# A change to a kernel

A Trainium2 kernel in raw Bass. Each change is traced through the code before it is run; then its result is given, and at the end why.

## The inputs

From the reference program:

~~~python
D_MODEL = 1024
BATCH = 1
SEQ = 256
DEPTH = 2
M_HEADS = 4
M_HEAD_DIM = 64
M_WIDTH = M_HEADS * M_HEAD_DIM
A_HEADS = 8
A_HEAD_DIM = 64
A_WIDTH = A_HEADS * A_HEAD_DIM
S_GROUPS = 16
S_GROUP_DIM = 16
S_WIDTH = S_GROUPS * S_GROUP_DIM
S_STATE = 64
D_MIX = M_WIDTH + A_WIDTH + S_WIDTH
CONV_K = 4
M_CHUNK = 64
MOBA_BLOCK = 256
MOBA_TOPK = 3
MOBA_QCHUNK = 32
ROPE_THETA = 500000.0
ROPE_DIM = A_HEAD_DIM // 4
N_GROUPS = 4
EXPERTS_PER_GROUP = 8
N_EXPERTS = N_GROUPS * EXPERTS_PER_GROUP
EXPERT_TOPK = 2
D_EXPERT = 512
DISPATCH_BLOCK = 128
EPS = 1e-6
COL_SIZES = [M_WIDTH, M_WIDTH, M_WIDTH, M_WIDTH, M_HEADS, M_HEADS,
             A_WIDTH, A_WIDTH, A_WIDTH,
             S_WIDTH]
D_IN = int(sum(COL_SIZES))
COL_SPLITS = [int(c) for c in np.cumsum(COL_SIZES)[:-1]]
kernel_name = "hymba_style_mlstm_moba_s5_hmoe"
F32 = jnp.float32
~~~

The reference program's inputs, by name, type and shape:

~~~text
x: float32 [1, 256, 1024]
norm1_g: float32 [2, 1024]
w_in: float32 [2, 1024, 2824]
m_bias_i: float32 [2, 4]
m_bias_f: float32 [2, 4]
m_conv_w: float32 [2, 4, 512]
m_conv_b: float32 [2, 512]
m_out_g: float32 [2, 4, 64]
a_q_g: float32 [2, 64]
a_k_g: float32 [2, 64]
a_out_g: float32 [2, 8, 64]
s_a_re: float32 [2, 16, 64]
s_a_im: float32 [2, 16, 64]
s_b_re: float32 [2, 16, 64, 16]
s_b_im: float32 [2, 16, 64, 16]
s_c_re: float32 [2, 16, 16, 64]
s_c_im: float32 [2, 16, 16, 64]
s_d: float32 [2, 16, 16]
s_log_dt: float32 [2, 16]
s_glu_w: float32 [2, 256, 256]
s_glu_b: float32 [2, 256]
s_out_g: float32 [2, 16, 16]
w_out: float32 [2, 1024, 1024]
norm2_g: float32 [2, 1024]
r_group_w: float32 [2, 1024, 4]
r_group_b: float32 [2, 4]
r_expert_w: float32 [2, 1024, 32]
r_expert_b: float32 [2, 32]
e_w_gate: float32 [2, 32, 1024, 512]
e_w_up: float32 [2, 32, 1024, 512]
e_w_down: float32 [2, 32, 512, 1024]
~~~

## The kernel

This version passes the check below. Parts that the changes do not touch are left out, as marked.

~~~python
import math
from contextlib import ExitStack
import numpy as np
import concourse.bass as bass
from concourse import mybir
L = 2
T = 256
D = 1024
P = 128
NT = T // P
KD = D // P
DIN = 2824
MH, AH, HD = 4, 8, 64
SG, SH, SS = 16, 16, 64
ST = SG * SS // P
NE, DE = 32, 512
KF = DE // P
UT = 32
PAIR = 2 * UT
NPAIR = NE // 2
MAXN = 32
NTILE = 9
TILE = 4096
EPS = 1e-6
NEG = -1e30
TURN = 6.283185
ROUND = 12582912.0
GRID = 3072.0
# ... lines 29 to 31 left out
ALU = mybir.AluOpType
ACT = mybir.ActivationFunctionType
X = mybir.AxisListType.X
C_IDENT = 0
C_MQK = 128
C_BEFORE = 256
C_ONES = 384
C_BLK = 512
C_CMASK = 640
C_T = 768
C_COS = C_T + T
C_SIN = C_COS + NT * 8
C_SEL = C_SIN + NT * 8
C_GID = C_SEL + MH * P
C_P = C_GID + NE
C_EPS = C_P + 1
C_MHALF = C_EPS + 1
NC = C_MHALF + 2
R_CW, R_CB, R_MG, R_AG, R_SG, R_SD, R_GB, R_LR, R_LI, R_DT = 0, 16, 20, 22, 26, 28, 30, 32, 40, 48
NR = 56
# ... lines 52 to 73 left out
def build(nc, out, consts, x, norm1_g, w_in, m_bias_i, m_bias_f, m_conv_w, m_conv_b, m_out_g, a_q_g, a_k_g, a_out_g,
          s_a_re, s_a_im, s_b_re, s_b_im, s_c_re, s_c_im, s_d, s_log_dt, s_glu_w, s_glu_b, s_out_g, w_out, norm2_g,
          r_group_w, r_group_b, r_expert_w, r_expert_b, e_w_gate, e_w_up, e_w_down):
    with ExitStack() as ctx:
        def sb(name, shape, dt=F32):
            return ctx.enter_context(nc.sbuf_tensor(name, shape, dt))
        def sem(name):
            return ctx.enter_context(nc.semaphore(name))
        ring = sb("ring", [P, NTILE, TILE])
        flat = ring[:, :, :].rearrange("p q n -> p (q n)")
        def over(tile, o, shape):
            n = math.prod(shape)
            names = " ".join(f"x{i}" for i in range(len(shape)))
            sizes = {f"x{i}": n for i, n in enumerate(shape)}
            return ring[:, tile, o:o + n].rearrange(f"p ({names}) -> p {names}", **sizes)
        cst = sb("cst", [P, NC])
        xres = sb("xres", [P, NT, D])
        xs = sb("xs", [P, NT, D])
        hT = sb("hT", [P, KD, T])
        mixT = sb("mixT", [P, KD, T])
# ... lines 94 to 99 left out
        gluw = sb("gluw", [P, 2, T])
        bc = sb("bc", [P, 2, 2, P])
        bi = sb("bi", [MH, 2])
        qk = over(8, 0, (NT, 2, 512))
        qkT = over(8, 2048, (2, 4, T))
        av = sb("av", [P, NT, 512])
        scr = sb("scr", [P, 1024])
        conv = over(7, 0, (4, T + 3))
        qkm = over(7, 1040, (4, T))
        vm = sb("vm", [P, NT, T])
        so = sb("so", [P, NT, T])
        tab = over(6, 0, (2, ST, T))
        uT = sb("uT", [P, 2, T])
        bT = sb("bT", [P, 4, P])
        cT = sb("cT", [P, 4, P])
        gr = over(7, 2064, (6, T))[0:MH]
        small = sb("small", [P, 202])
        ctl = sb("ctl", [1, 2 + 2 * NPAIR], I32)
        past = sb("past", [1, 2])
        idx = sb("idx", [P, 2, NT, 8], U32)
        gains = (mixT[:, 0:4, :].rearrange("p c t -> p (c t)"), av[:, :, :].rearrange("p a n -> p (a n)"))
# ... lines 121 to 131 left out
        xTe = work[:, 0:512].rearrange("p (k s) -> p k s", k=KD)
        Y = work[:, 512:1024]
# ... lines 134 to 136 left out
        hx = work[:, 1792:2048]
        hit = scr[:, 0:128].rearrange("p (j s) -> p j s", j=NT)
        hitw = scr[:, 128:384].rearrange("p (j h s) -> p j h s", j=NT, h=2)
        hit2 = scr[:, 384:640].rearrange("p (a j s) -> p a j s", a=2, j=NT)
        rt = so[:, :, :].rearrange("p j n -> p (j n)")
        rv = vm[:, :, :].rearrange("p j n -> p (j n)")
        PS = ctx.enter_context(nc.psum_tensor("PS", [P, 8, 512], F32))
        ident = cst[:, C_IDENT:C_IDENT + P]
# ... lines 145 to 148 left out
        s_gain = [sem(f"gain_in_{i + 1}") for i in range(2)]
        s_par = sem("small_weights_in")
        NPAR = 23
        s_win = [sem(f"w_in_{c}") for c in range(6)]
        s_wo = sem("w_out_in")
        s_tile = [sem(f"expert_tile_in_{t}") for t in range(NTILE)]
        s_pj = sem("projected")
# ... lines 156 to 244 left out
        s_xf = sem("x_final")
        s_out = sem("stored")
        s_hit0 = sem("first_hits_ready")
        s_hit = sem("pair_hits_ready")
        s_gath = sem("pair_gathered")
        s_xte = sem("pair_xT_ready")
        s_gd = sem("pair_gate_product")
        s_ud = sem("pair_up_product")
        s_dd = sem("pair_down_product")
        s_used = (s_gd, s_ud, s_dd)
# ... lines 255 to 262 left out
        s_moe = sem("moe_sums_ready")
        def sc(o, n=ST):
            return small[:, o:o + n]
        ss, rs = sc(0, 2), sc(2, 2)
# ... lines 267 to 286 left out
        sh = rt[:, 142:146].rearrange("p (a j) -> p a j", a=2)
# ... lines 288 to 300 left out
        C_NP, C_PASS = 1, 1 + NPAIR
# ... lines 302 to 306 left out
        we_v = [w.rearrange("l e (p k) f -> (l e) p (k f)", p=P) for w in (e_w_gate, e_w_up, e_w_down)]
        CH = [[(2568, 256), (1024, 8)], [(0, 512)], [(512, 512)], [(1032, 512)], [(1544, 512)], [(2056, 512)]]
        def wchunk(c):
            w = sum(n for _, n in CH[c])
            t = (3, 4, 5, 0, 1, 2)[c]
            return ring[:, t, 0:KD * w].rearrange("p (k n) -> p k n", k=KD)
        wout = flat[:, 3 * TILE:5 * TILE].rearrange("p (k n) -> p k n", k=KD)
        SLOT = (0, 6, 3)
        LOADS = (11, 11, 10)
        def at(ap, l):
            return ap[bass.ds(l, 1)]
        block = ctx.enter_context(nc.Block())
        def wait_apart(eng, s, value):
            if isinstance(value, int):
                eng.wait_ge(s, value)
                return
            value = eng.to_reg(value)
            eng.wait_ge(s_cst, 16)
            eng.wait_ge(s, value)
        QK_BANK = (1, 2, 3, 1)
        def unit(u):
            if u < 2:
                return 0, P, range(u, AH, 2)
            h0 = (0, 4, 1, 5)[u - 2]
            return 1, T, range(h0, h0 + 3, 2)
        def load_small(eng, l):
            eng.dma_start(gains[0], at(norm1_g, l)[0:1, :].broadcast_to([P, D])).then_inc(s_gain[0], 16)
            n = 0
            def par(dst, src):
                nonlocal n
                n += 1
                eng.dma_start(dst, src).then_inc(s_par, 16)
            def row(r, src, k):
                par(rows[r:r + k, :], src)
            row(R_LR, at(s_a_re, l).rearrange("l (i a) s -> (l i) (a s)", a=2), ST)
            row(R_LI, at(s_a_im, l).rearrange("l (i a) s -> (l i) (a s)", a=2), ST)
            par(ldt[:, 0:2], at(s_log_dt, l).rearrange("l (i a) -> (l i) a", a=2))
            row(R_CW, at(m_conv_w, l).rearrange("l j (c p) -> (l j c) p", p=P), 16)
            row(R_CB, at(m_conv_b, l).rearrange("l (c p) -> (l c) p", p=P), 4)
            row(R_MG, at(m_out_g, l).rearrange("l (c h) d -> (l c) (h d)", h=2), 2)
            row(R_AG, at(a_out_g, l).rearrange("l (c h) d -> (l c) (h d)", h=2), 4)
            row(R_SG, at(s_out_g, l).rearrange("l (c h) d -> (l c) (h d)", h=8), 2)
            row(R_SD, at(s_d, l).rearrange("l (c h) d -> (l c) (h d)", h=8), 2)
            row(R_GB, at(s_glu_b, l).rearrange("l (c p) -> (l c) p", p=P), 2)
            for r, (b, c) in enumerate(((s_b_re, s_c_re), (s_b_im, s_c_im))):
                par(bmat[:, r], at(b, l).rearrange("l (i a) s h -> (l a s) i h", a=2))
                par(cmat[:, r], at(c, l).rearrange("l (c g) h s -> (l g h) c s", c=2))
            par(gluw[:, :, :], at(s_glu_w, l).rearrange("l (c p) n -> (l p) c n", p=P))
            par(bi[:, 0:1], at(m_bias_i, l).rearrange("l h -> h l"))
            par(bi[:, 1:2], at(m_bias_f, l).rearrange("l h -> h l"))
            par(qkg[:, 0, :], at(a_q_g, l).broadcast_to([P, HD]))
            par(qkg[:, 1, :], at(a_k_g, l).broadcast_to([P, HD]))
            par(rw[:, :, 0:4], at(r_group_w, l).rearrange("l (p k) n -> (l p) k n", k=KD))
            par(rw[:, :, 4:36], at(r_expert_w, l).rearrange("l (p k) n -> (l p) k n", k=KD))
            par(rb[:, 0:4], at(r_group_b, l).broadcast_to([P, 4]))
            par(rb[:, 4:36], at(r_expert_b, l).broadcast_to([P, NE]))
            assert n == NPAR, n
        @block.sync
        def _(sp):
            def load_expert(l, e, m, kind):
                t = SLOT[m] + kind
                sp.dma_start(ring[:, t, :], we_v[kind][bass.ds(l * NE + e, 1)][0]).then_inc(s_tile[t], 16)
            def load_chunk(c, l):
                a = 0
                for c0, n in CH[c]:
                    sp.dma_start(wchunk(c)[:, :, a:a + n], at(win_v, l)[0, :, :, c0:c0 + n]).then_inc(s_win[c], 16)
                    a += n
            load_small(sp, 0)
            for c in range(6):
                load_chunk(c, 0)
            def layer(l, last):
                wait_apart(sp, s_pj, 12 * l + 4)
                sp.dma_start(wout, at(wo_v, l)[0]).then_inc(s_wo, 16)
                wait_apart(sp, s_pj, 12 * l + 6)
                load_expert(l, 2, 2, 2)
                for kind in range(3):
                    wait_apart(sp, s_pj, 12 * l + (8 + 2 * kind))
                    load_expert(l, 0, 0, kind)
                wait_apart(sp, s_mixm, l + 1)
                load_expert(l, 1, 1, 1)
                wait_apart(sp, s_xr, ST * l + ST)
                wait_apart(sp, s_xi, ST * l + ST)
                load_expert(l, 1, 1, 0)
                wait_apart(sp, s_onT, 2 * l + 2)
                load_expert(l, 1, 1, 2)
                wait_apart(sp, s_op, 2 * l + 2)
                load_expert(l, 2, 2, 0)
                load_expert(l, 2, 2, 1)
                wait_apart(sp, s_ctl, l + 1)
                if not last:
                    load_small(sp, l + 1)
                def passes_done(i):
                    return sp.value_load(ctl[0:1, bass.ds(i + (C_PASS + 1), 1)], min_val=1, max_val=L * MAXN)
                def next_expert(e, m, before):
                    done = passes_done(before)
                    for kind in range(3):
                        wait_apart(sp, s_used[kind], done)
                        load_expert(l, e, m, kind)
                with sp.Fori(0, 4) as i:
                    for m in range(6):
                        next_expert(i * 6 + (m + 3), m % 3, i * 3 + m // 2)
                for e in range(27, NE):
                    next_expert(e, e % 3, (e - 3) // 2)
                if not last:
                    for m, cs in ((2, (0, 1, 2)), (0, (3, 4, 5))):
                        done = passes_done(14 if m == 2 else 15)
                        for kind, c in enumerate(cs):
                            wait_apart(sp, s_used[kind], done)
                            load_chunk(c, l + 1)
            for l in range(L):
                layer(l, l == L - 1)
            sp.wait_ge(s_xf, L)
            sp.dma_start(out_v, xres[:, :, :]).then_inc(s_out, 16)
            sp.wait_ge(s_out, 16)
        def phases(eng, hf, tmp):
            r = slice(4 * hf, 4 * hf + 4)
            tt = cst[:, C_T:C_T + T].unsqueeze(1).broadcast_to([P, 4, T])
# ... lines 424 to 443 left out
        def _(pool):
            pool.wait_ge(s_cst, 16)
            def rsqrt_rows(n):
                pool.wait_ge(s_ss, n + 1)
                pool.tensor_tensor(rs, ss, cst[:, C_MHALF:C_MHALF + 2], ALU.pow).then_inc(s_rs, 1)
            for l in range(L):
                rsqrt_rows(2 * l)
                pool.wait_ge(s_phi, l + 1)
                phases(pool, 1, rnd).then_inc(s_frac, 1)
                def turn_in(i):
                    b = i % 2
                    pool.wait_ge(s_bu, ST * l + (i + 1))
                    if i >= 2:
                        pool.wait_ge(s_xr, ST * l + (i - 1))
                    pool.tensor_tensor(ptmp[:, 0, :], tab[:, 0, i, :], bu[:, b, 1, :], ALU.mult)
                    pool.tensor_tensor(ptmp[:, 1, :], tab[:, 1, i, :], bu[:, b, 0, :], ALU.mult)
                    pool.drain()
                    pool.tensor_tensor(zz[:, b, 1, :], ptmp[:, 0, :], ptmp[:, 1, :], ALU.subtract).then_inc(s_wi, 1)
                    pool.drain()
                def turn_out(i):
                    b = i % 2
                    pool.wait_ge(s_zi, ST * l + (i + 1))
                    pool.tensor_tensor(ptmp[:, 0, :], tab[:, 1, i, :], zz[:, b, 0, :], ALU.mult)
                    pool.tensor_tensor(ptmp[:, 1, :], tab[:, 0, i, :], zz[:, b, 1, :], ALU.mult)
                    pool.drain()
                    pool.tensor_tensor(bu[:, b, 1, :], ptmp[:, 0, :], ptmp[:, 1, :], ALU.add).then_inc(s_xi, 1)
                    pool.drain()
                pool.wait_ge(s_tab, 2 * l + 1)
                turn_in(0)
                for i in range(ST):
                    if i + 1 == ST // 2:
                        pool.wait_ge(s_tab, 2 * l + 2)
                    if i + 1 < ST:
                        turn_in(i + 1)
                    turn_out(i)
                wait_apart(pool, s_pv, 6 * l + 6)
                pool.dma_start(gains[1], at(norm2_g, l)[0:1, :].broadcast_to([P, D])).then_inc(s_gain[1], 16)
                rsqrt_rows(2 * l + 1)
        @block.scalar
        def _(act):
            def gathered(l, n):
                act.wait_ge(s_gath, n + l + 1)
                act.copy(xTe.rearrange("p k s -> p (k s)"), PS[:, 0, :]).then_inc(s_xte, 1)
            def one_pass(l, n):
                act.wait_ge(s_gd, n + 1)
                act.activation(es, PS[:, 1, 0:256], ACT.Exp, scale=-1.0).then_inc(s_eg, 1)
                gathered(l, n + 1)
                act.wait_ge(s_hps, n + 1)
                act.copy(hTe.rearrange("p c s -> p (c s)"), PS[:, 2, 256:512]).then_inc(s_hte, 1)
                act.wait_ge(s_dd, n + 1)
                act.copy(Y, PS[:, 3, :]).then_inc(s_ys, 1)
            def half_turned(n, j):
                for b in (1, 3):
                    act.wait_ge(s_xT, 8 * n + 4 * j + b + 1)
                    act.copy(hT[:, 2 * b:2 * b + 2, :].rearrange("p k t -> p (k t)"), PS[:, b, :]).then_inc(s_hTa, 1)
            act.dma_start(cst[:, :], consts).then_inc(s_cst, 16)
            act.dma_start(xres[:, :, :], x_v).then_inc(s_x, 16)
            act.wait_ge(s_cst, 16)
            for l in range(L):
                half_turned(l, 0)
                act.wait_ge(s_pc, l + 1)
                act.activation(dtc, pc[:, R_DT:R_DT + ST], ACT.Exp).then_inc(s_dt, 1)
                act.wait_ge(s_lr, l + 1)
                act.activation(mag, t0, ACT.Exp).then_inc(s_mag, 1)
                act.wait_ge(s_pj, 12 * l + 1)
                act.copy(uT[:, :, :].rearrange("p a n -> p (a n)"), PS[:, 0, :]).then_inc(s_uT, 1)
                act.wait_ge(s_cvz, l + 1)
                for c in range(2):
                    act.wait_ge(s_pj, 12 * l + (3 + c))
                    act.copy(conv[:, 2 * c:2 * c + 2, 3:T + 3],
                             PS[:, 2 + c, :].rearrange("p (a t) -> p a t", a=2)).then_inc(s_cv, 1)
                act.wait_ge(s_cTp, l + 1)
                act.copy(cT[:, :, :].rearrange("p a n -> p (a n)"), PS[:, 5, :]).then_inc(s_cT, 1)
                act.wait_ge(s_gf, l + 1)
                act.activation(gr[:, 2, :], gr[:, 1, :], ACT.Exp)
# ... lines 519 to 537 left out
                def rms(out_, in_, w):
                    act.activation(out_, in_, ACT.Ln, bias=eps, scale=1.0 / w)
                    act.drain()
                    return act.activation(out_, out_, ACT.Exp, scale=-0.5)
                def copy_bu(i):
                    act.wait_ge(s_bup, ST * l + (i + 1))
                    if i >= 2:
                        act.wait_ge(s_y, ST * l + (i - 1))
                    act.copy(bu[:, i % 2, :, :].rearrange("p c t -> p (c t)"), PS[:, 6, :]).then_inc(s_bu, 1)
# ... lines 547 to 596 left out
                act.activation(pex, pex, ACT.Exp).then_inc(s_rge, 1)
                act.wait_ge(s_rv, l + 1)
                act.activation(dif, dif, ACT.Exp).then_inc(s_rve, 1)
                wait_apart(act, s_ctl, l + 1)
                total = act.value_load(c_tot, min_val=NPAIR, max_val=MAXN - 1)
                p0 = act.value_load(c_p0, min_val=0, max_val=(L - 1) * (MAXN - 1))
                gathered(l, p0)
                with act.Fori(0, total) as q:
                    one_pass(l, p0 + q)
        @block.vector
        def _(dve):
            V = nc.vector
            V.memset(past[:, :], 0.0)
            V.drain()
            def norm_rows(n, l, gi):
# ... lines 612 to 616 left out
                dve.wait_ge(s_rs, 2 * l + (gi + 1))
                dve.wait_ge(s_gain[gi], 16 * l + 16)
                for j in range(NT):
                    last = V.scalar_tensor_tensor(xs[:, j, :], xres[:, j, :], rs[:, j:j + 1], gains[gi], ALU.mult, ALU.mult)
# ... lines 621 to 625 left out
            def hits(ready):
                for j in range(NT):
                    V.tensor_scalar(hit[:, j, :], iota, sh[:, 0, j:j + 1], None, ALU.is_equal)
                V.drain()
                for j in range(NT):
                    last = V.scalar_tensor_tensor(hit[:, j, :], iota, sh[:, 1, j:j + 1], hit[:, j, :], ALU.is_equal,
                                                  ALU.add)
                last.then_inc(ready, 1)
                V.drain()
                return V.tensor_scalar(sh, sh, -float(PAIR), None, ALU.add)
            def one_pass(l, n):
                for j in range(NT):
                    for a in range(2):
                        V.tensor_scalar(hit2[:, a, j, :], iota, sw[:, a, j:j + 1], wgt[:, j, a:a + 1], ALU.is_equal,
                                        ALU.mult)
                V.drain()
                for h in range(2):
                    last = V.tensor_tensor(hitw[:, :, h, :], hit2[:, 0], hit2[:, 1], ALU.add)
                last.then_inc(s_hw, 1)
                V.tensor_scalar(sw, sw, -float(PAIR), None, ALU.add)
                dve.wait_ge(s_gath, n + l + 1)
                hits(s_hit)
                dve.wait_ge(s_eg, n + 1)
                V.tensor_scalar(es, es, 1.0, None, ALU.add)
                V.drain()
                V.reciprocal(es, es)
                V.drain()
                V.tensor_tensor(es, es, PS[:, 1, 0:256], ALU.mult)
                V.drain()
                dve.wait_ge(s_ud, n + 1)
                V.tensor_tensor(hx, es, PS[:, 2, 0:256], ALU.mult).then_inc(s_h, 1)
                dve.wait_ge(s_wt, n + 1)
                V.tensor_copy(hitT.rearrange("p j t -> p (j t)"), PS[:, 1, 256:512]).then_inc(s_wpt, 1)
            def bcast(ap, n):
                return ap.unsqueeze(len(ap.shape)).broadcast_to(list(ap.shape) + [n])
            dve.wait_ge(s_cst, 16)
            dve.wait_ge(s_x, 16)
            for l in range(L):
                V.memset(conv[:, :, 0:3], 0.0).then_inc(s_cvz, 1)
                dve.wait_ge(s_par, l * (16 * NPAR) + 16 * NPAR)
                V.tensor_copy(ldt[:, 2:2 + P].rearrange("i (a s) -> i a s", a=2),
# ... lines 667 to 754 left out
                def turn_out(i):
                    b = i % 2
                    dve.wait_ge(s_wi, ST * l + (i + 1))
                    V.tensor_tensor_scan(zz[:, b, 1, :], mag[:, i:i + 1].broadcast_to([P, T]), zz[:, b, 1, :], 0.0,
                                         ALU.mult, ALU.add).then_inc(s_zi, 1)
                    V.drain()
                    V.tensor_tensor(va, tab[:, 0, i, :], zz[:, b, 0, :], ALU.mult)
                    V.tensor_tensor(vb, tab[:, 1, i, :], zz[:, b, 1, :], ALU.mult)
                    V.drain()
                    V.tensor_tensor(bu[:, b, 0, :], va, vb, ALU.subtract).then_inc(s_xr, 1)
                    V.drain()
# ... lines 766 to 879 left out
                def mix_m():
                    dve.wait_ge(s_hmT, l + 1)
                    for c in range(2):
                        last = V.tensor_scalar(mixT[:, c, :], PS[:, 0, T * c:T * c + T], pc[:, R_MG + c:R_MG + c + 1],
                                               None, ALU.mult)
                    last.then_inc(s_mixm, 1)
                def maxima(u):
                    j, w, hs = unit(u)
                    m = amx[:, j, hs.start:hs.stop:2]
                    dve.wait_ge(s_as, 6 * l + (u + 1))
                    V.tensor_reduce(m, PS[:, u % 2, :].rearrange("p (h k) -> p h k", k=w), X, ALU.max)
                    V.drain()
                    V.tensor_scalar(m, m, -0.125, None, ALU.mult).then_inc(s_mx, 1)
                def turned(u):
                    dve.wait_ge(s_pTp, 6 * l + (u + 1))
                    if u >= 2:
                        dve.wait_ge(s_pv, 6 * l + (u - 1))
                    V.tensor_copy(probT[:, u % 2, :], PS[:, 2 + u % 2, :]).then_inc(s_pT, 1)
# ... lines 898 to 1052 left out
                V.memset(hitT, 0.0)
                V.drain()
                V.tensor_copy(sw, sh)
                hits(s_hit0).then_inc(s_hit, 1)
                V.tensor_scalar(upr, pend[0:1, :], past[:, 0:1], None, ALU.add)
                V.tensor_copy(c_p0, past[:, 0:1])
                V.tensor_copy(c_tot, pend[0:1, NPAIR - 1:NPAIR])
                V.tensor_copy(ctl[:, C_NP:C_NP + NPAIR], npass[0:1, :])
                V.drain()
                V.tensor_copy(past[:, 0:1], upr[:, NPAIR - 1:NPAIR])
                V.tensor_copy(ctl[:, C_PASS + 1:C_PASS + 1 + NPAIR], upr).then_inc(s_ctl, 1)
                wait_apart(dve, s_ctl, l + 1)
                total = dve.value_load(c_tot, min_val=NPAIR, max_val=MAXN - 1)
                p0 = dve.value_load(c_p0, min_val=0, max_val=(L - 1) * (MAXN - 1))
                with dve.Fori(0, total) as q:
                    one_pass(l, p0 + q)
                dve.wait_ge(s_moe, l + 1)
                for j in range(NT):
                    last = V.tensor_tensor(xres[:, j, :], xres[:, j, :],
# ... lines 1072 to 1075 left out
        def _(pe):
            def turn_xs(l, gi):
                pe.wait_ge(s_xs, 2 * l + (gi + 1))
                for k in range(KD):
                    for j in range(NT):
                        o = (k % 2) * T + j * P
                        last = pe.transpose(PS[:, k // 2, o:o + P], xs[:, j, k::KD], ident)
                    if k % 2:
                        last.then_inc(s_xT, 1)
                pe.wait_ge(s_hTv, 4 * l + (2 * gi + 2))
                pe.wait_ge(s_hTa, 4 * l + (2 * gi + 2))
            def gather():
                for k in range(KD):
                    for j in range(NT):
                        last = pe.matmul(PS[:, 0, PAIR * k:PAIR * k + PAIR], xs[:, j, k::KD], hit[:, j, :],
                                         start=j == 0, stop=j == NT - 1)
                last.then_inc(s_gath, 1)
            def combine(n, last_pass):
                pe.wait_ge(s_ys, n + 1)
                for j in range(NT):
                    for h in range(2):
                        r = slice(64 * h, 64 * h + 64)
                        last = pe.matmul(PS[:, 4 + 2 * j + h, :], hitT[r, j, :], Y[r, :], start=False, stop=last_pass)
                return last
            def one_pass(l, n, i, i3):
                slots = [SLOT[(2 * i + u) % 3] for u in range(2)]
                loads = [l * (16 * LOADS[(2 * i + u) % 3]) + i3 * 32 + 16 * ((2 * i + u) // 3 + 1) for u in range(2)]
                def arrived(kind):
                    for u in range(2):
                        wait_apart(pe, s_tile[slots[u] + kind], loads[u])
                def in_product(kind, bank):
                    arrived(kind)
                    w = [ring[:, slots[u] + kind, :].rearrange("p (k n c) -> p k n c", k=KD, c=KF) for u in range(2)]
                    for k in range(KD):
                        for h in range(2):
                            for u in range(2):
                                o = 64 * h + UT * u
                                last = pe.matmul(PS[o:o + UT, bank, 0:256], xTe[:, k, UT * u:UT * u + UT],
                                                 w[u][:, k, :, 2 * h:2 * h + 2], start=k == 0, stop=k == KD - 1)
                    last.then_inc(s_used[kind], 1)
                pe.wait_ge(s_xte, n + l + 1)
                in_product(0, 1)
                combine(n, False)
                in_product(1, 2)
                pe.wait_ge(s_hit, n + l + 2)
                gather()
                pe.wait_ge(s_h, n + 1)
                for c in range(2):
                    last = pe.transpose(PS[:, 2, T + P * c:T + P * c + P], hx[:, c::2], ident)
                last.then_inc(s_hps, 1)
                pe.wait_ge(s_hw, n + 1)
                for j in range(NT):
                    last = pe.transpose(PS[:, 1, T + P * j:T + P * j + P],
                                        hitw[:, j, :, :].rearrange("p h s -> p (h s)"), ident)
                last.then_inc(s_wt, 1)
                arrived(2)
                pe.wait_ge(s_hte, n + 1)
                w = [ring[:, slots[u] + 2, :].rearrange("p (k n) -> p k n", k=KF) for u in range(2)]
                for c in range(KF):
                    for h in range(2):
                        for u in range(2):
                            o = 64 * h + UT * u
                            hc = 64 * (c // 2) + UT * u
                            last = pe.matmul(PS[o:o + UT, 3, :], hTe[:, c % 2, hc:hc + UT],
                                             w[u][:, c, 512 * h:512 * h + 512], start=c == 0, stop=c == KF - 1)
                last.then_inc(s_dd, 1)
                pe.wait_ge(s_wpt, n + 1)
            pe.sem_inc(s_ys, 1)
            pe.wait_ge(s_cst, 16)
            for l in range(L):
                wait_apart(pe, s_par, l * (16 * NPAR) + 16 * NPAR)
                wait_apart(pe, s_xs, 2 * l + 1)
                pe.transpose(PS[:, 4, 0:R_DT], rows[:, :], ident[0:R_DT, 0:R_DT])
                wait_apart(pe, s_dr, l + 1)
                pe.transpose(PS[:, 4, R_DT:NR], ldt[:, 2:2 + P], ident[0:ST, 0:ST]).then_inc(s_pcp, 1)
                turn_xs(l, 0)
                def by_feature(job, bank, half, c, col, m, o=0):
                    for k in range(KD):
                        last = pe.matmul(PS[o:o + m, bank, T * half:T * half + T], wchunk(c)[:, k, col:col + m],
                                         hT[:, k, :], start=k == 0, stop=k == KD - 1)
                    if job:
                        last.then_inc(s_pj, 1)
                def by_token(j, bank, c):
                    for k in range(KD):
                        last = pe.matmul(PS[:, bank, :], hT[:, k, P * j:P * j + P], wchunk(c)[:, k, 0:512],
                                         start=k == 0, stop=k == KD - 1)
                    last.then_inc(s_pj, 1)
                pe.wait_ge(s_win[0], 32 * l + 32)
                by_feature(0, 0, 0, 0, 0, P)
# ... lines 1165 to 1194 left out
                def decay(h):
                    if h == 0:
                        pe.wait_ge(s_gT, l + 1)
                    else:
                        pe.wait_ge(s_de, MH * l + h)
                    for o, t0_, n in ((0, 0, T), (T, P, P)):
                        pe.matmul(PS[:, 4, o:o + n], cst[0:MH, C_SEL + P * h:C_SEL + P * h + P],
                                  gr[:, 5, t0_:t0_ + n], start=True, stop=False)
                        last = pe.matmul(PS[:, 4, o:o + P], mqk, ident, start=False, stop=True)
                    last.then_inc(s_dp, 1)
                def score(h):
                    r = slice(64 * (h % 2), 64 * (h % 2) + 64)
                    for o, s0, t0_, n in ((0, 0, 0, T), (T, P, P, P)):
                        last = pe.matmul(PS[:, 5, o:o + n], qkm[r, 2 + h // 2, s0:s0 + P], qkm[r, h // 2, t0_:t0_ + n],
                                         start=True, stop=True)
                    last.then_inc(s_sp, 1)
                def turn_b():
                    pe.wait_ge(s_bb, l + 1)
                    for i in range(4):
                        last = pe.transpose(PS[:, 6, P * i:P * i + P], scr[:, 512 + P * i:512 + P * i + P], ident)
                    last.then_inc(s_bTp, 1)
                def bu_product(i):
                    r = slice(32 * (i % 4), 32 * (i % 4) + 32)
                    if i == 0:
                        pe.wait_ge(s_bT, l + 1)
                    else:
                        pe.wait_ge(s_bu, ST * l + i)
                    for c in range(2):
                        last = pe.matmul(PS[:, 6, T * c:T * c + T], bT[r, 2 * c + i // 4, :], uT[r, i // 4, :],
                                         start=True, stop=True)
                    last.then_inc(s_bup, 1)
                def v_part(h):
                    j = h // 2
                    if h == 0:
                        pe.wait_ge(s_win[5], 16 * l + 16)
                    if h % 2 == 0:
                        pe.wait_ge(s_aq, 4 * l + (j + 1))
                    for k in range(4 * (h % 2), 4 * (h % 2) + 4):
                        last = pe.matmul(PS[:, 2 + j, :], hT[:, k, P * j:P * j + P], wchunk(5)[:, k, 0:512],
                                         start=k == 0, stop=k == KD - 1)
                    if h % 2 == 1:
                        last.then_inc(s_pj, 1)
                def y_product(i):
                    m = 32 * (i % 4)
                    pe.wait_ge(s_xr, ST * l + (i + 1))
                    pe.wait_ge(s_xi, ST * l + (i + 1))
                    for c in range(2):
                        last = pe.matmul(PS[m:m + 32, 7, T * (i // 4):T * (i // 4) + T], cT[:, 2 * c + i // 4, m:m + 32],
                                         bu[:, i % 2, c, :], start=c == 0, stop=c == 1)
                    last.then_inc(s_y, 1)
# ... lines 1245 to 1300 left out
                def turn_probs(u):
                    pe.wait_ge(s_pr, 6 * l + (u + 1))
                    if u >= 2:
                        pe.wait_ge(s_pT, 6 * l + (u - 1))
                    for i in range(4):
                        last = pe.transpose(PS[:, 2 + u % 2, P * i:P * i + P], prob[:, u % 2, P * i:P * i + P], ident)
                    last.then_inc(s_pTp, 1)
                def values(u):
                    j, w, hs = unit(u)
                    pe.wait_ge(s_pT, 6 * l + (u + 1))
                    for i, h in enumerate(hs):
                        for k in range(w // P):
                            last = pe.matmul(PS[:, 4 + j, HD * h:HD * h + HD], probT[:, u % 2, w * i + P * k:w * i + P * k + P],
                                             av[:, k, HD * h:HD * h + HD], start=k == 0, stop=k == w // P - 1)
                    last.then_inc(s_pv, 1)
# ... lines 1316 to 1353 left out
                def out_part(j, ks):
                    for n2 in range(2):
                        for k in ks:
                            last = pe.matmul(PS[:, 2 * j + n2, :], mixT[:, k, P * j:P * j + P],
                                             wout[:, k, 512 * n2:512 * n2 + 512], start=k == 0, stop=k == KD - 1)
                    return last
# ... lines 1360 to 1368 left out
                pe.wait_ge(s_mixs, l + 1)
                for j in range(NT):
                    out_part(j, range(6, KD)).then_inc(s_op, 1)
                turn_xs(l, 1)
                for j in range(NT):
                    for k in range(KD):
                        last = pe.matmul(PS[:, 0, 64 * j:64 * j + 36], hT[:, k, P * j:P * j + P], rw[:, k, :],
# ... lines 1376 to 1381 left out
                pe.matmul(PS[:, 1, NE:2 * NE], bef, mks[:, 1, :], start=False, stop=True)
                pe.matmul(PS[:, 1, 2 * NE:3 * NE], ones, mks[:, 0, :], start=True, stop=False)
                pe.matmul(PS[:, 1, 2 * NE:3 * NE], ones, mks[:, 1, :], start=False, stop=True).then_inc(s_rk, 1)
                zero = cst[32:64, C_SEL:C_SEL + P]
                for b in range(4, 8):
                    pe.matmul(PS[:, b, :], zero, cst[32:64, C_T:C_T + 512], start=True, stop=False)
                pe.wait_ge(s_hit0, l + 1)
                gather()
                wait_apart(pe, s_ctl, l + 1)
                def expert_pair(i, i3):
                    passes = pe.value_load(ctl[0:1, bass.ds(i3 * 3 + (C_NP + i), 1)], min_val=1, max_val=MAXN // 2)
                    past_n = pe.value_load(ctl[0:1, bass.ds(i3 * 3 + (C_PASS + i), 1)], min_val=0, max_val=L * MAXN)
                    with pe.Fori(0, passes) as q:
                        one_pass(l, past_n + q, i, i3)
# ... lines 1396 to 1399 left out
                n = pe.value_load(ctl[0:1, C_PASS + NPAIR:C_PASS + NPAIR + 1], min_val=1, max_val=L * MAXN)
                combine(n, True).then_inc(s_moe, 1)
_INS = ["x", "norm1_g", "w_in", "m_bias_i", "m_bias_f", "m_conv_w", "m_conv_b", "m_out_g", "a_q_g", "a_k_g", "a_out_g",
        "s_a_re", "s_a_im", "s_b_re", "s_b_im", "s_c_re", "s_c_im", "s_d", "s_log_dt", "s_glu_w", "s_glu_b", "s_out_g",
        "w_out", "norm2_g", "r_group_w", "r_group_b", "r_expert_w", "r_expert_b", "e_w_gate", "e_w_up", "e_w_down"]
def kernel(**inputs):
# ... lines 1406 to 1413 left out
    args = [nc.dram_tensor(name, a.shape, _mybir.dt.from_np(a.dtype), kind="ExternalInput").ap()
            for name, a in arrays.items()]
    out = nc.dram_tensor("out_0_dram", (1, T, D), _mybir.dt.float32, kind="ExternalOutput").ap()
# ... lines 1417 to 1420 left out
~~~

## The check

Each version is built for the chip and then run in the instruction-level simulator with its race detector on. The run must end, and the outputs must be finite and agree with the reference within bounds. A version can fail by a data race, a semaphore race, a deadlock, NaN or inf, wrong values, a read of memory that it has not written, or a refusal by the build. The simulator fills memory that was never written with NaN and refuses most reads of bytes that still belong to an earlier tile. The race detector takes semaphore waits and drains, with what follows from them, as order. Queue order serves between TensorE's matmuls and transposes, except in the row-tile case below; on another engine it does not order a compute instruction's write after an earlier compute instruction's read, whatever the distance. It also counts as data races, when nothing orders them, two engines on one PSUM bank and 32-partition quadrant, reads included; two matmuls from different row tiles of one tiling mode into one bank and quadrant; and two Pool instructions in which different Q7 cores both read or both write the same 16 partitions, the cores being counted from each operand's start partition. A wait on an engine's compute instruction covers its earlier compute instructions. Most reads of SBUF or PSUM bytes last written under another tensor's name are refused, padding included.

## Change 1, to the kernel above

~~~diff
--- before.py
+++ after.py
@@ -100,19 +100,19 @@
         gluw = sb("gluw", [P, 2, T])
         bc = sb("bc", [P, 2, 2, P])
         bi = sb("bi", [MH, 2])
-        qk = over(8, 0, (NT, 2, 512))
-        qkT = over(8, 2048, (2, 4, T))
+        qk = over(5, 0, (NT, 2, 512))
+        qkT = over(5, 2048, (2, 4, T))
         av = sb("av", [P, NT, 512])
         scr = sb("scr", [P, 1024])
-        conv = over(7, 0, (4, T + 3))
-        qkm = over(7, 1040, (4, T))
+        conv = over(4, 0, (4, T + 3))
+        qkm = over(4, 1040, (4, T))
         vm = sb("vm", [P, NT, T])
         so = sb("so", [P, NT, T])
-        tab = over(6, 0, (2, ST, T))
+        tab = over(3, 0, (2, ST, T))
         uT = sb("uT", [P, 2, T])
         bT = sb("bT", [P, 4, P])
         cT = sb("cT", [P, 4, P])
-        gr = over(7, 2064, (6, T))[0:MH]
+        gr = over(4, 2064, (6, T))[0:MH]
         small = sb("small", [P, 202])
         ctl = sb("ctl", [1, 2 + 2 * NPAIR], I32)
         past = sb("past", [1, 2])
@@ -137,6 +137,7 @@
         hx = work[:, 1792:2048]
         hit = scr[:, 0:128].rearrange("p (j s) -> p j s", j=NT)
         hitw = scr[:, 128:384].rearrange("p (j h s) -> p j h s", j=NT, h=2)
+        rows_g = mixT[:, 6:8, :].rearrange("p k t -> p (k t)")
         hit2 = scr[:, 384:640].rearrange("p (a j s) -> p a j s", a=2, j=NT)
         rt = so[:, :, :].rearrange("p j n -> p (j n)")
         rv = vm[:, :, :].rearrange("p j n -> p (j n)")
@@ -245,8 +246,14 @@
         s_xf = sem("x_final")
         s_out = sem("stored")
         s_hit0 = sem("first_hits_ready")
+        s_gath0 = sem("first_gathered")
+        s_gs0 = sem("first_rows_copied")
+        s_rT0 = sem("first_rows_turned")
+        s_xte0 = sem("first_xT_ready")
         s_hit = sem("pair_hits_ready")
         s_gath = sem("pair_gathered")
+        s_gs = sem("pair_rows_copied")
+        s_rT = sem("pair_rows_turned")
         s_xte = sem("pair_xT_ready")
         s_gd = sem("pair_gate_product")
         s_ud = sem("pair_up_product")
@@ -308,11 +315,17 @@
         CH = [[(2568, 256), (1024, 8)], [(0, 512)], [(512, 512)], [(1032, 512)], [(1544, 512)], [(2056, 512)]]
         def wchunk(c):
             w = sum(n for _, n in CH[c])
-            t = (3, 4, 5, 0, 1, 2)[c]
+            t = (6, 7, 8, 0, 1, 2)[c]
             return ring[:, t, 0:KD * w].rearrange("p (k n) -> p k n", k=KD)
-        wout = flat[:, 3 * TILE:5 * TILE].rearrange("p (k n) -> p k n", k=KD)
-        SLOT = (0, 6, 3)
-        LOADS = (11, 11, 10)
+        wout = flat[:, 6 * TILE:8 * TILE].rearrange("p (k n) -> p k n", k=KD)
+        NLOAD = 3 * NE
+        def expert_of(n):
+            return 2 * (n // 6) + n % 2
+        def kind_of(n):
+            return n % 6 // 2
+        def arrivals(l, n):
+            t = n % NTILE
+            return t, 16 * (l * len(range(t, NLOAD, NTILE)) + n // NTILE + 1)
         def at(ap, l):
             return ap[bass.ds(l, 1)]
         block = ctx.enter_context(nc.Block())
@@ -329,8 +342,9 @@
                 return 0, P, range(u, AH, 2)
             h0 = (0, 4, 1, 5)[u - 2]
             return 1, T, range(h0, h0 + 3, 2)
+        def load_gain(eng, l):
+            eng.dma_start(gains[0], at(norm1_g, l)[0:1, :].broadcast_to([P, D])).then_inc(s_gain[0], 16)
         def load_small(eng, l):
-            eng.dma_start(gains[0], at(norm1_g, l)[0:1, :].broadcast_to([P, D])).then_inc(s_gain[0], 16)
             n = 0
             def par(dst, src):
                 nonlocal n
@@ -363,56 +377,58 @@
             assert n == NPAR, n
         @block.sync
         def _(sp):
-            def load_expert(l, e, m, kind):
-                t = SLOT[m] + kind
-                sp.dma_start(ring[:, t, :], we_v[kind][bass.ds(l * NE + e, 1)][0]).then_inc(s_tile[t], 16)
+            def load_matrix(l, n, pairs_on=0):
+                t = n % NTILE
+                sp.dma_start(ring[:, t, :], we_v[kind_of(n)][bass.ds(pairs_on * 2 + (l * NE + expert_of(n)), 1)][0]
+                             ).then_inc(s_tile[t], 16)
             def load_chunk(c, l):
                 a = 0
                 for c0, n in CH[c]:
                     sp.dma_start(wchunk(c)[:, :, a:a + n], at(win_v, l)[0, :, :, c0:c0 + n]).then_inc(s_win[c], 16)
                     a += n
-            load_small(sp, 0)
+            load_gain(sp, 0)
             for c in range(6):
                 load_chunk(c, 0)
             def layer(l, last):
                 wait_apart(sp, s_pj, 12 * l + 4)
                 sp.dma_start(wout, at(wo_v, l)[0]).then_inc(s_wo, 16)
                 wait_apart(sp, s_pj, 12 * l + 6)
-                load_expert(l, 2, 2, 2)
-                for kind in range(3):
-                    wait_apart(sp, s_pj, 12 * l + (8 + 2 * kind))
-                    load_expert(l, 0, 0, kind)
+                load_matrix(l, 8)
+                for n in range(3):
+                    wait_apart(sp, s_pj, 12 * l + (8 + 2 * n))
+                    load_matrix(l, n)
                 wait_apart(sp, s_mixm, l + 1)
-                load_expert(l, 1, 1, 1)
+                load_matrix(l, 4)
                 wait_apart(sp, s_xr, ST * l + ST)
                 wait_apart(sp, s_xi, ST * l + ST)
-                load_expert(l, 1, 1, 0)
+                load_matrix(l, 3)
                 wait_apart(sp, s_onT, 2 * l + 2)
-                load_expert(l, 1, 1, 2)
+                load_matrix(l, 5)
                 wait_apart(sp, s_op, 2 * l + 2)
-                load_expert(l, 2, 2, 0)
-                load_expert(l, 2, 2, 1)
+                load_matrix(l, 6)
+                load_matrix(l, 7)
                 wait_apart(sp, s_ctl, l + 1)
                 if not last:
+                    load_gain(sp, l + 1)
                     load_small(sp, l + 1)
-                def passes_done(i):
-                    return sp.value_load(ctl[0:1, bass.ds(i + (C_PASS + 1), 1)], min_val=1, max_val=L * MAXN)
-                def next_expert(e, m, before):
-                    done = passes_done(before)
-                    for kind in range(3):
-                        wait_apart(sp, s_used[kind], done)
-                        load_expert(l, e, m, kind)
-                with sp.Fori(0, 4) as i:
-                    for m in range(6):
-                        next_expert(i * 6 + (m + 3), m % 3, i * 3 + m // 2)
-                for e in range(27, NE):
-                    next_expert(e, e % 3, (e - 3) // 2)
+                def tile_free(n, i3=0):
+                    i = (n - NTILE) // 6
+                    done = sp.value_load(ctl[0:1, bass.ds(i3 * 3 + (C_PASS + 1 + i), 1)], min_val=1, max_val=L * MAXN)
+                    wait_apart(sp, s_used[kind_of(n - NTILE)], done)
+                with sp.Fori(0, 4) as i3:
+                    for n in range(NTILE, NTILE + 18):
+                        if n % 2:
+                            tile_free(n, i3)
+                        load_matrix(l, n, i3 * 3)
+                for n in range(NTILE + 72, NLOAD):
+                    if n % 2:
+                        tile_free(n)
+                    load_matrix(l, n)
                 if not last:
-                    for m, cs in ((2, (0, 1, 2)), (0, (3, 4, 5))):
-                        done = passes_done(14 if m == 2 else 15)
-                        for kind, c in enumerate(cs):
-                            wait_apart(sp, s_used[kind], done)
-                            load_chunk(c, l + 1)
+                    for c in range(6):
+                        if c % 2 == 0 or c == 3:
+                            tile_free(NLOAD + c)
+                        load_chunk(c, l + 1)
             for l in range(L):
                 layer(l, l == L - 1)
             sp.wait_ge(s_xf, L)
@@ -481,15 +497,19 @@
                 rsqrt_rows(2 * l + 1)
         @block.scalar
         def _(act):
-            def gathered(l, n):
-                act.wait_ge(s_gath, n + l + 1)
-                act.copy(xTe.rearrange("p k s -> p (k s)"), PS[:, 0, :]).then_inc(s_xte, 1)
-            def one_pass(l, n):
+            def rows_gathered(gath, gs, n):
+                act.wait_ge(gath, n + 1)
+                act.copy(rows_g, PS[:, 0, :]).then_inc(gs, 1)
+            def rows_turned(gT, xte, n):
+                act.wait_ge(gT, n + 1)
+                act.copy(xTe.rearrange("p k s -> p (k s)"), PS[:, 0, :]).then_inc(xte, 1)
+            def one_pass(n):
                 act.wait_ge(s_gd, n + 1)
                 act.activation(es, PS[:, 1, 0:256], ACT.Exp, scale=-1.0).then_inc(s_eg, 1)
-                gathered(l, n + 1)
+                rows_gathered(s_gath, s_gs, n)
                 act.wait_ge(s_hps, n + 1)
                 act.copy(hTe.rearrange("p c s -> p (c s)"), PS[:, 2, 256:512]).then_inc(s_hte, 1)
+                rows_turned(s_rT, s_xte, n)
                 act.wait_ge(s_dd, n + 1)
                 act.copy(Y, PS[:, 3, :]).then_inc(s_ys, 1)
             def half_turned(n, j):
@@ -498,6 +518,7 @@
                     act.copy(hT[:, 2 * b:2 * b + 2, :].rearrange("p k t -> p (k t)"), PS[:, b, :]).then_inc(s_hTa, 1)
             act.dma_start(cst[:, :], consts).then_inc(s_cst, 16)
             act.dma_start(xres[:, :, :], x_v).then_inc(s_x, 16)
+            load_small(act, 0)
             act.wait_ge(s_cst, 16)
             for l in range(L):
                 half_turned(l, 0)
@@ -597,12 +618,13 @@
                 act.activation(pex, pex, ACT.Exp).then_inc(s_rge, 1)
                 act.wait_ge(s_rv, l + 1)
                 act.activation(dif, dif, ACT.Exp).then_inc(s_rve, 1)
+                rows_gathered(s_gath0, s_gs0, l)
+                rows_turned(s_rT0, s_xte0, l)
                 wait_apart(act, s_ctl, l + 1)
                 total = act.value_load(c_tot, min_val=NPAIR, max_val=MAXN - 1)
                 p0 = act.value_load(c_p0, min_val=0, max_val=(L - 1) * (MAXN - 1))
-                gathered(l, p0)
                 with act.Fori(0, total) as q:
-                    one_pass(l, p0 + q)
+                    one_pass(p0 + q)
         @block.vector
         def _(dve):
             V = nc.vector
@@ -632,8 +654,8 @@
                                                   ALU.add)
                 last.then_inc(ready, 1)
                 V.drain()
-                return V.tensor_scalar(sh, sh, -float(PAIR), None, ALU.add)
-            def one_pass(l, n):
+                V.tensor_scalar(sh, sh, -float(PAIR), None, ALU.add)
+            def one_pass(n):
                 for j in range(NT):
                     for a in range(2):
                         V.tensor_scalar(hit2[:, a, j, :], iota, sw[:, a, j:j + 1], wgt[:, j, a:a + 1], ALU.is_equal,
@@ -643,7 +665,6 @@
                     last = V.tensor_tensor(hitw[:, :, h, :], hit2[:, 0], hit2[:, 1], ALU.add)
                 last.then_inc(s_hw, 1)
                 V.tensor_scalar(sw, sw, -float(PAIR), None, ALU.add)
-                dve.wait_ge(s_gath, n + l + 1)
                 hits(s_hit)
                 dve.wait_ge(s_eg, n + 1)
                 V.tensor_scalar(es, es, 1.0, None, ALU.add)
@@ -1053,7 +1074,7 @@
                 V.memset(hitT, 0.0)
                 V.drain()
                 V.tensor_copy(sw, sh)
-                hits(s_hit0).then_inc(s_hit, 1)
+                hits(s_hit0)
                 V.tensor_scalar(upr, pend[0:1, :], past[:, 0:1], None, ALU.add)
                 V.tensor_copy(c_p0, past[:, 0:1])
                 V.tensor_copy(c_tot, pend[0:1, NPAIR - 1:NPAIR])
@@ -1064,8 +1085,9 @@
                 wait_apart(dve, s_ctl, l + 1)
                 total = dve.value_load(c_tot, min_val=NPAIR, max_val=MAXN - 1)
                 p0 = dve.value_load(c_p0, min_val=0, max_val=(L - 1) * (MAXN - 1))
+                dve.wait_ge(s_gath0, l + 1)
                 with dve.Fori(0, total) as q:
-                    one_pass(l, p0 + q)
+                    one_pass(p0 + q)
                 dve.wait_ge(s_moe, l + 1)
                 for j in range(NT):
                     last = V.tensor_tensor(xres[:, j, :], xres[:, j, :],
@@ -1084,12 +1106,19 @@
                         last.then_inc(s_xT, 1)
                 pe.wait_ge(s_hTv, 4 * l + (2 * gi + 2))
                 pe.wait_ge(s_hTa, 4 * l + (2 * gi + 2))
-            def gather():
+            def gather(ready):
+                for j in range(NT):
+                    for h in range(2):
+                        last = pe.matmul(PS[64 * h:64 * h + 64, 0, :], hit[:, j, :], xs[:, j, 512 * h:512 * h + 512],
+                                         start=j == 0, stop=j == NT - 1)
+                last.then_inc(ready, 1)
+            def turn_gathered(ready):
                 for k in range(KD):
-                    for j in range(NT):
-                        last = pe.matmul(PS[:, 0, PAIR * k:PAIR * k + PAIR], xs[:, j, k::KD], hit[:, j, :],
-                                         start=j == 0, stop=j == NT - 1)
-                last.then_inc(s_gath, 1)
+                    for h in range(2):
+                        r = slice(64 * h, 64 * h + 64)
+                        last = pe.matmul(PS[r, 0, PAIR * k:PAIR * k + PAIR], rows_g[r, k::KD], ident[r, r], start=True,
+                                         stop=True)
+                last.then_inc(ready, 1)
             def combine(n, last_pass):
                 pe.wait_ge(s_ys, n + 1)
                 for j in range(NT):
@@ -1098,14 +1127,13 @@
                         last = pe.matmul(PS[:, 4 + 2 * j + h, :], hitT[r, j, :], Y[r, :], start=False, stop=last_pass)
                 return last
             def one_pass(l, n, i, i3):
-                slots = [SLOT[(2 * i + u) % 3] for u in range(2)]
-                loads = [l * (16 * LOADS[(2 * i + u) % 3]) + i3 * 32 + 16 * ((2 * i + u) // 3 + 1) for u in range(2)]
-                def arrived(kind):
+                def weights(kind):
                     for u in range(2):
-                        wait_apart(pe, s_tile[slots[u] + kind], loads[u])
+                        t, count = arrivals(l, 6 * i + 2 * kind + u)
+                        wait_apart(pe, s_tile[t], i3 * 32 + count)
+                        yield ring[:, t, :]
                 def in_product(kind, bank):
-                    arrived(kind)
-                    w = [ring[:, slots[u] + kind, :].rearrange("p (k n c) -> p k n c", k=KD, c=KF) for u in range(2)]
+                    w = [t.rearrange("p (k n c) -> p k n c", k=KD, c=KF) for t in weights(kind)]
                     for k in range(KD):
                         for h in range(2):
                             for u in range(2):
@@ -1113,12 +1141,12 @@
                                 last = pe.matmul(PS[o:o + UT, bank, 0:256], xTe[:, k, UT * u:UT * u + UT],
                                                  w[u][:, k, :, 2 * h:2 * h + 2], start=k == 0, stop=k == KD - 1)
                     last.then_inc(s_used[kind], 1)
-                pe.wait_ge(s_xte, n + l + 1)
+                pe.wait_ge(s_xte, n + 1)
                 in_product(0, 1)
                 combine(n, False)
                 in_product(1, 2)
-                pe.wait_ge(s_hit, n + l + 2)
-                gather()
+                pe.wait_ge(s_hit, n + 1)
+                gather(s_gath)
                 pe.wait_ge(s_h, n + 1)
                 for c in range(2):
                     last = pe.transpose(PS[:, 2, T + P * c:T + P * c + P], hx[:, c::2], ident)
@@ -1128,9 +1156,10 @@
                     last = pe.transpose(PS[:, 1, T + P * j:T + P * j + P],
                                         hitw[:, j, :, :].rearrange("p h s -> p (h s)"), ident)
                 last.then_inc(s_wt, 1)
-                arrived(2)
+                pe.wait_ge(s_gs, n + 1)
+                turn_gathered(s_rT)
+                w = [t.rearrange("p (k n) -> p k n", k=KF) for t in weights(2)]
                 pe.wait_ge(s_hte, n + 1)
-                w = [ring[:, slots[u] + 2, :].rearrange("p (k n) -> p k n", k=KF) for u in range(2)]
                 for c in range(KF):
                     for h in range(2):
                         for u in range(2):
@@ -1141,6 +1170,7 @@
                 last.then_inc(s_dd, 1)
                 pe.wait_ge(s_wpt, n + 1)
             pe.sem_inc(s_ys, 1)
+            pe.sem_inc(s_xte, 1)
             pe.wait_ge(s_cst, 16)
             for l in range(L):
                 wait_apart(pe, s_par, l * (16 * NPAR) + 16 * NPAR)
@@ -1369,6 +1399,9 @@
                 pe.wait_ge(s_mixs, l + 1)
                 for j in range(NT):
                     out_part(j, range(6, KD)).then_inc(s_op, 1)
+                zero = cst[32:64, C_SEL:C_SEL + P]
+                for b in range(4, 8):
+                    pe.matmul(PS[:, b, :], zero, cst[32:64, C_T:C_T + 512], start=True, stop=False)
                 turn_xs(l, 1)
                 for j in range(NT):
                     for k in range(KD):
@@ -1382,12 +1415,12 @@
                 pe.matmul(PS[:, 1, NE:2 * NE], bef, mks[:, 1, :], start=False, stop=True)
                 pe.matmul(PS[:, 1, 2 * NE:3 * NE], ones, mks[:, 0, :], start=True, stop=False)
                 pe.matmul(PS[:, 1, 2 * NE:3 * NE], ones, mks[:, 1, :], start=False, stop=True).then_inc(s_rk, 1)
-                zero = cst[32:64, C_SEL:C_SEL + P]
-                for b in range(4, 8):
-                    pe.matmul(PS[:, b, :], zero, cst[32:64, C_T:C_T + 512], start=True, stop=False)
                 pe.wait_ge(s_hit0, l + 1)
-                gather()
+                gather(s_gath0)
+                pe.wait_ge(s_gs0, l + 1)
+                turn_gathered(s_rT0)
                 wait_apart(pe, s_ctl, l + 1)
+                pe.wait_ge(s_xte0, l + 1)
                 def expert_pair(i, i3):
                     passes = pe.value_load(ctl[0:1, bass.ds(i3 * 3 + (C_NP + i), 1)], min_val=1, max_val=MAXN // 2)
                     past_n = pe.value_load(ctl[0:1, bass.ds(i3 * 3 + (C_PASS + i), 1)], min_val=0, max_val=L * MAXN)
~~~

### Trace

1. Hunks in order.
 - `over` views: qk/qkT go from tile 8 to 5, conv/qkm/gr from 7 to 4, tab from 6 to 3.
 - `rows_g` is a new view of mixT[:, 6:8]. New semaphores: s_gath0, s_gs0, s_rT0, s_xte0, s_gs, s_rT.
 - `wchunk` tiles become (6,7,8,0,1,2) and wout takes tiles 6 and 7. SLOT/LOADS give way to matrix n in tile n % 9, with `arrivals`.
 - load_gain is split from load_small. Layer 0's load_small moves to the Activation queue.
 - SP loads become load_matrix/tile_free, with a new loop for the next layer's chunks.
 - ACT gets rows_gathered/rows_turned. DVE loses its s_gath wait and the extra s_hit increment.
 - PE gets a new gather, turn_gathered and `weights`, an initial increment of s_xte, and earlier zero matmuls.

2. Preamble tile moves. Chunks 0, 1, 2 sit in tiles 6, 7, 8, and wout takes 6 and 7 after `s_pj` 12l+4, when chunks 0 and 1 are consumed. Matrix 8 goes to tile 8 after 12l+6, and matrices 0 to 2 go to tiles 0 to 2 after 8, 10, 12. Matrix 4 (tile 4: conv, qkm, gr) follows s_mixm. Matrix 3 (tile 3: tab) follows s_xr/s_xi, matrix 5 (tile 5: qk) follows s_onT, and matrices 6 and 7 (wout) follow s_op. This is the old scheme with tiles 3-5 and 6-8 exchanged, and each wait moved with its tile.

3. Matrix numbering. n=0..5 are e0 gate, e1 gate, e0 up, e1 up, e0 down, e1 down; n=6 is e2 gate. On PE, pair i reads 6i + 2kind + u. The loop adds 18 loads per trip, which is two per tile, so `i3 * 32` is right. Tiles 0-5 get 11 loads and 6-8 get 10, from `len(range(t, 96, 9))`. Pair 15's n=90 is tile 0, 16·(90//9+1)=176. If called as i=0, i3=5, the count is 16+160=176. The counts agree.

4. Does the main load loop free tiles in time? n=9 frees matrix 0 (kind 0, pair 0); n=10 needs matrix 1, same kind and pair, already covered. n=11 frees matrix 2 (up), n=13 frees matrix 4 (down). The first matrix of each kind is even and n = pred + 9 is odd, so `if n % 2: tile_free(n, i3)` waits exactly at each new kind. A middle trip, i3=2, n=15: pred 6 gives i=1, and it reads C_PASS+1+7, pair 7; the matrix is 6+36=42, pair 7. Last: n=95 frees 86 (86%6=2, kind 1, pair 14). No gap through n=95.

5. The chunk loop: `for c in range(6): if c % 2 == 0 or c == 3: tile_free(NLOAD + c)`, with n = 96 + c, pred = 87 + c:
 - c=0: tile 6, pred 87, up of pair 14. Waits on s_used[1].
 - c=1: tile 7, pred 88, 88%6=4, kind 2 (down), pair 14. No call, since 1 is neither even nor 3.
 - c=2: tile 8, pred 89, down of pair 14. Waits on s_dd, but after chunk 1 has been issued.
 - c=3: tile 0, pred 90, gate of pair 15. Waits.
 - c=4: tile 1, pred 91, gate of pair 15. Waits again on the same count.
 - c=5: tile 2, pred 92, 92%6=2, up of pair 15. No call.
The kind changes at c=1, 3, 5, and waits exist at 0, 2, 3, 4.

6. Can another wait on SP cover tile 7 at c=1? The latest s_dd wait before it is at n=91: pred 82, 82%6=4, pair 13. n=93 waits for gate of pair 14; n=95 and c=0 wait for up of pair 14. PE issues, after `in_product(1, 2)` increments s_ud, the gather, transposes, turn_gathered, `weights(2)` and then the down matmuls reading ring[:, 7, :], ended by `last.then_inc(s_dd, 1)`. Nothing makes SP wait for that s_dd before `sp.dma_start(wchunk(c)...)` for chunk 1. Chunk 1 writes 8·512=4096 columns, all of tile 7. So the DMA write is unordered with PE's reads of e28's down matrix. It is also unordered with the DMA load of matrix 88, whose arrival PE awaits only in `weights(2)`. This is reached in layer 0, where `if not last` holds.

7. c=5: the last waits on SP are gate of pair 15 and down of pair 14; tile 2 is still read by the up product of pair 15, whose s_ud is not awaited. A second race of the same sort.

8. The new gather: `PS[64h:64h+64, 0, :]` from hit [128,64] and 512 columns of xs is one bank. Accumulation for h=0 lies in quadrants 0-1 and for h=1 in 2-3. The Trainium skill says the start flag clears only the written quadrants of the bank, so interleaving j outside h keeps both sums. turn_gathered uses rows r as K=64 and writes partitions r; the two row tiles reach different quadrants. Output [q, s] = rows[s, 8q+k], on partition 64h+q is column 8(64h+q)+k, the old xTe layout.

9. Bank 0 and rows_g order: PE turns after s_gs (rows copied out); the next pass's gather follows `pe.wait_ge(s_xte, n + 1)`, which the previous pass's rows_turned meets because PE's own sem_inc supplies the first 1. ACT's rows_g write in pass n follows s_gath, after PE's turn of pass n-1. mixT 6:8 was last read by out_part, ahead of the first gather on PE; gains[0] uses 0:4. ACT writes xTe now before s_ctl; where `work` lies is left out.

10. The dropped DVE s_gath wait: DVE rewrites hit in pass n after s_wt of pass n-1, and PE issued gather before those transposes; a wait on an engine's compute instruction covers its earlier compute instructions. The first pass is held by `dve.wait_ge(s_gath0, l + 1)`. s_hit counts one per pass, and PE waits n+1. These counts meet.

11. Deadlock: in one pass ACT does exp, rows copy, hTe copy, xTe copy, Y copy. PE produces s_gd, s_gath, s_hps, s_rT, s_dd in that order, and waits s_gs before s_rT and s_hte after it. No cycle. The zero matmuls now precede turn_xs, which uses banks 0-3; they touch 4-7, whose last readers lie partly in left-out lines. load_small from Activation fills s_par to 368 before SP adds layer 1's, after s_ctl.

12. Weighing: the layout, counts and new handoffs hold on the printed lines. The missing frees at c=1 and c=5 leave DMA writes to tiles 7 and 2 with no order against PE's weight reads, on every schedule, first at the end of layer 0. Wrong values are possible too, but the race detector should report the unordered pair. The forecast is a data race on ring tile 7.

Verdict before the run: it fails with a data race (chance of passing: 4 in 100).

### Result

The version failed with a data race.

~~~text
RaceCondition: Single-core race (core 0)
WRITE(ring) without proper synchronization with prior op WRITE(ring) that updates expert_tile_in_7 to 160, but this WRITE only waited on expert_tile_in_7 >= 144. Both are SDMA packets (numbered per (queue, engine) ring, over the whole run, in the order their producers registered them): prior is packets on HWDGE queue of SP (qSPDynamicHW) engines 0,1,2,3,4,5,6,7,8,9,10,11,12,13,14,15 (#121 on engine 0); current is packets on HWDGE queue of SP (qSPDynamicHW) engines 0,1,2,3,4,5,6,7,8,9,10,11,12,13,14,15 (#131 on engine 0): same ring (engine 0), but no packet from #121 up to (not including) #131  [cut]
Prior Instruction I-350 :  SP DMACopy out=[dt.float32@ring_set+28672:[[36864, 128], [1, 4096]]] in=[dt.float32@in_e_w_down_dram_set+14680064:[[4096, 128], [1, 4096]]] queue=qSPDynamicHW mode=Copy oob_is_err=True cce_op=AluOpType.bypass single_packet=False ant_dge_precooked=True  update:S[expert_tile_in_7]+=16
Current Instruction I-415 :  SP DMACopy out=[dt.float32@ring_set+28672:[[36864, 128], [512, 8], [1, 512]]] in=[dt.float32@in_w_in_dram_set+2891776:[[2824, 1024], [1, 1], [1, 512]]] queue=qSPDynamicHW mode=Copy oob_is_err=True cce_op=AluOpType.bypass single_packet=False ant_dge_precooked=False  update:S[w_in_1]+=16
~~~

## Trying a fix

Steps 5 to 7 found it. Prior I-350 is matrix 88, expert 28's down, raising expert_tile_in_7 to 160; current I-415 is layer 1's chunk 1. The wait at c=1 must supply that order; c=5 has the same gap. The message is cut.

~~~diff
--- before.py
+++ after.py
@@ -427,5 +427,5 @@
                 if not last:
                     for c in range(6):
-                        if c % 2 == 0 or c == 3:
+                        if c % 2:
                             tile_free(NLOAD + c)
                         load_chunk(c, l + 1)
~~~

Waits at c=1, 3, 5 cover down of pair 14, then gate and up of pair 15. Chunk 0 is covered by n=95, which waits for up of pair 14; chunks 2 and 4 share their predecessors' counts. The highest index, 33, is the last of ctl's 34 entries. PE reaches all these increments without the new chunks, so no deadlock follows. A second fault in layer 1 or in left-out lines is the remaining risk. Chance of passing: 90 in 100.

The patched version passed the check.

The patched version passed, which confirms the waits at c = 1, 3 and 5 in the simulator; it was not run on a chip. The patch cures the fault: SP now waits for the down products of pair 14 and the up products of pair 15 before their tiles are refilled. It drops only waits that earlier ones cover and gives up no part of the change. Chunk 5's gap had no run of its own.

## Why change 1 failed

The deciding rule is in the message, and the Trainium skill's DMA page agrees: a shared queue does not order one DMA's write after an earlier DMA's write; a wait on the completion semaphore does. SP may take that wait through PE's product. Before the change, `wait_apart(sp, s_used[kind], done)` stood before every chunk of the next layer, with the kind of the weights being replaced. A chip could overwrite expert weights still to be read (not run).

The trace in hindsight. The forecast before the first run was right. Steps 5 and 6 decided it, and step 6 also named the reported pair, chunk 1's DMA against the load of matrix 88. Step 7's second fault, chunk 5 over tile 2, was never reported by itself; the patched version waits at c = 5, so it lacks that fault. The pass clears, for the simulator, the gather, turning and semaphore counts of steps 8 to 11. Steps 2, 9 and 11 rested partly on left-out lines: the projection jobs, the place of `work`, and the earlier readers of banks 4 to 7.

To carry over. When a ring's refill waits are thinned to one per group, list for each refill the old tile's last reader, and check that a wait at or before that refill covers it, especially where a separate loop takes over at the end of the ring.
